# A change to a kernel

A Trainium2 kernel in Tile. Each change is traced through the code before it is run; then its result is given, and at the end why.

## The inputs

From the reference program:

~~~python
D_MODEL = 1024
BATCH = 1
SEQ = 512
DEPTH = 1
CONV_DIM = 512
CONV_WIDTH = 31
GLA_HEADS = 4
GLA_DK = 128
GLA_DV = 256
GLA_LOWRANK = 16
GLA_TAU = 16.0
GLA_CHUNK = 64
QK_DIM = GLA_HEADS * GLA_DK
V_DIM = GLA_HEADS * GLA_DV
N_BRANCH = 2
N_GROUPS = 4
EXPERTS_PER_GROUP = 8
N_EXPERTS = N_GROUPS * EXPERTS_PER_GROUP
TOP_K = 2
D_EXPERT = 512
EPS = 1e-6
N_MOD = 6
IN_SIZES = (2 * CONV_DIM, QK_DIM, QK_DIM, V_DIM, V_DIM, GLA_LOWRANK, N_BRANCH * D_MODEL)
IN_DIM = 2 * CONV_DIM + 2 * QK_DIM + 2 * V_DIM + GLA_LOWRANK + N_BRANCH * D_MODEL
kernel_name = "hybrid_conv_gla_hmoe_adaln_block"
_drawn_inputs = setup_inputs
def setup_inputs(seed: int = 0) -> dict:
    key = jax.random.key(seed)
    ks = jax.random.split(key, 32)
    f32 = jnp.float32
    L, D = DEPTH, D_MODEL
    def nrm(k, shape, scale):
        return jax.random.normal(k, shape, f32) * scale
    def gain(k, shape):
        return 1.0 + 0.05 * jax.random.normal(k, shape, f32)
    return {
        "x": jax.random.normal(ks[0], (BATCH, SEQ, D), f32),
        "c": jax.random.normal(ks[1], (BATCH, D), f32),
        "w_ada": nrm(ks[2], (L, D, N_MOD * D), 0.5 * D ** -0.5),
        "b_ada": nrm(ks[3], (L, N_MOD * D), 0.02),
        "g_norm1": gain(ks[4], (L, D)),
        "w_in": nrm(ks[5], (L, D, IN_DIM), D ** -0.5),
        "w_dw": nrm(ks[6], (L, CONV_WIDTH, 1, CONV_DIM), CONV_WIDTH ** -0.5),
        "b_dw": nrm(ks[7], (L, CONV_DIM), 0.02),
        "g_conv_ln": gain(ks[8], (L, CONV_DIM)),
        "b_conv_ln": nrm(ks[9], (L, CONV_DIM), 0.02),
        "w_conv_pw": nrm(ks[10], (L, CONV_DIM, D), CONV_DIM ** -0.5),
        "b_conv_pw": nrm(ks[11], (L, D), 0.02),
        "w_a2": nrm(ks[12], (L, GLA_LOWRANK, QK_DIM), GLA_LOWRANK ** -0.5),
        "b_a2": nrm(ks[13], (L, QK_DIM), 0.02),
        "g_gla_norm": gain(ks[14], (L, V_DIM)),
        "w_gla_o": nrm(ks[15], (L, V_DIM, D), V_DIM ** -0.5),
        "w_out": nrm(ks[16], (L, D, D), D ** -0.5),
        "g_norm2": gain(ks[17], (L, D)),
        "w_router_g": nrm(ks[18], (L, D, N_GROUPS), D ** -0.5),
        "b_router_g": nrm(ks[19], (L, N_GROUPS), 0.01),
        "w_router_e": nrm(ks[20], (L, D, N_EXPERTS), D ** -0.5),
        "b_router_e": nrm(ks[21], (L, N_EXPERTS), 0.01),
        "w1": nrm(ks[22], (L, N_EXPERTS, D, D_EXPERT), D ** -0.5),
        "w3": nrm(ks[23], (L, N_EXPERTS, D, D_EXPERT), D ** -0.5),
        "w2": nrm(ks[24], (L, N_EXPERTS, D_EXPERT, D), D_EXPERT ** -0.5),
        "w_ada_f": nrm(ks[25], (D, 2 * D), 0.5 * D ** -0.5),
        "b_ada_f": nrm(ks[26], (2 * D,), 0.02),
        "g_final": gain(ks[27], (D,)),
    }
def setup_inputs(seed=0):
    import zlib
    import numpy as np
    out = dict(_drawn_inputs(seed))
    spreads = {}
    factors = {'b_ada': 3.148,
     'g_norm1': 4.174,
     'b_dw': 8.0,
     'g_conv_ln': 6.823,
     'b_conv_ln': 23.778,
     'b_conv_pw': 23.677,
     'b_a2': 8.0,
     'g_gla_norm': 7.477,
     'g_norm2': 3.353,
     'b_router_g': 8.0,
     'b_router_e': 31.064}
    for name, (base, spread) in spreads.items():
        noise = np.random.default_rng([zlib.crc32(name.encode()), seed]).standard_normal(out[name].shape)
        drawn = base * np.exp(spread * noise) if base else spread * noise
        out[name] = __import__('jax').numpy.asarray(drawn.astype(out[name].dtype))
    for name, factor in factors.items():
        out[name] = (out[name] * factor).astype(out[name].dtype)
    return out
~~~

## The kernel

This version passes the check below. Parts that the changes do not touch are left out, as marked.

~~~python
from contextlib import ExitStack
import concourse.bass as bass
import concourse.tile as tile
from concourse import mybir
from concourse._compat import with_exitstack
from concourse.masks import make_identity
F32 = mybir.dt.float32
F32R = mybir.dt.float32r
BF16 = mybir.dt.bfloat16
I32 = mybir.dt.int32
U32 = mybir.dt.uint32
AF = mybir.ActivationFunctionType
ALU = mybir.AluOpType
PSUM = bass.MemoryType.PSUM
P = 128
S = 512
D = 1024
ND = D // P
NT = S // P
# ... lines 20 to 22 left out
H = 4
# ... lines 24 to 27 left out
NG = 4
EPG = 8
NE = NG * EPG
NR = NG + NE
NP = NE // 2
# ... lines 33 to 43 left out
CW = 256
LO_EVERY, LO_V = 2, 1
@with_exitstack
def kernel_body(ctx: ExitStack, tc: tile.TileContext, a, dbg=None):
    nc = tc.nc
    V, A, G, T, SY = nc.vector, nc.scalar, nc.gpsimd, nc.tensor, nc.sync
    def tt(out, in0, in1, op):
        V.tensor_tensor(out, in0, in1, op=op)
    def stt(out, in0, scalar, in1, op0, op1):
        V.scalar_tensor_tensor(out, in0, scalar, in1, op0=op0, op1=op1)
    def split(src, hi, lo):
        A.copy(hi, src)
        tt(lo, src, hi.bitcast(F32), ALU.subtract)
    cp = ctx.enter_context(tc.tile_pool(name="cp", bufs=1))
    ps = ctx.enter_context(tc.tile_pool(name="ps", bufs=1, space=PSUM))
    ctx.enter_context(tc.manual_schedule(engines={mybir.EngineType.SP}))
# ... lines 60 to 65 left out
    def tl(tag, name, shape=None, dt=F32):
        n, w = LOW.get(tag) or HIGH[tag]
        return (plo if tag in LOW else pa).tile([P, w] if shape is None else list(shape), dt, tag=tag, bufs=n, name=name)
    def bank(tag, name):
        n = {"mm": 4, "tr": 2, "g": 2}[tag]
        return ps.tile([P, 512], F32, tag=tag, bufs=n, name=name)
# ... lines 72 to 107 left out
    ident = cp.tile([P, P], F32, name="ident")
# ... lines 109 to 130 left out
    V.tensor_scalar(iota128, ii, 1.0, None, op0=ALU.add)
# ... lines 132 to 150 left out
    pt = bank("tr", "pt_c1")
    T.transpose(pt[:, 0:32], rows1, ident[0:32, 0:32])
    V.tensor_copy(cols1, pt[:, 0:32])
    cact = cp.tile([P, ND], F32, name="cact")
# ... lines 155 to 157 left out
    for t in range(NT):
        junk = tl("sr", f"junk{t}")
        A.activation(junk, xin[t], AF.Square, accum_out=ssx[:, t:t + 1])
    A.activation(rx, ssx, AF.Sqrt, bias=epsc, scale=1.0 / D)
# ... lines 162 to 164 left out
    uhi = cp.tile([P, ND, S], F32R, tag="U", bufs=2, name="uhi")
    ulo = cp.tile([P, ND, S], F32R, tag="U", bufs=2, name="ulo")
# ... lines 167 to 175 left out
    def passes(mm, o, ahi, alo, bhi, blo, first, last):
        mm(o, ahi, bhi, start=first, stop=False)
        mm(o, ahi, blo, start=False, stop=False)
        mm(o, alo, bhi, start=False, stop=last)
    for j in range(ND):
# ... lines 181 to 183 left out
        for k in range(ND):
# ... lines 185 to 187 left out
            else:
                stt(ac, w, cact[:, k:k + 1], ac, ALU.mult, ALU.add)
        px = bank("tr", f"px{j}")
        for t in range(NT):
            T.transpose(px[:, t * P:(t + 1) * P], xin[t][:, j * P:(j + 1) * P], ident)
        pc = bank("tr", f"pc{j}")
        for g in range(2):
            T.matmul(pc[:, g:g + 1], ac[:, g * P:(g + 1) * P], ones[:, 0:1], start=True, stop=True)
        ab = pa.tile([P, 2], F32, tag="ab", bufs=2, name=f"ab{j}")
        tt(ab, pc[:, 0:2], cols1[:, 8 + j:8 + j + 9:8], ALU.add)
        amul = pa.tile([P, 1], F32, tag="amul", bufs=2, name=f"amul{j}")
        stt(amul, ab[:, 1:2], 1.0, cols1[:, 24 + j:25 + j], ALU.add, ALU.mult)
        uf = tl("qk", f"uf{j}")
        A.activation(uhi[:, j, :], px, AF.Identity, bias=ab[:, 0:1], scale=amul)
        A.activation(uf, px, AF.Identity, bias=ab[:, 0:1], scale=amul)
        G.tensor_tensor(ulo[:, j, :], uf, uhi[:, j, :].bitcast(F32), op=ALU.subtract)
        whi = tl("hi", f"whi0_{j}", (P, 2, CW), F32R)
        wlo = tl("lo", f"wlo0_{j}", (P, 2, CW), F32R)
        A.copy(whi, wst[j])
        G.tensor_tensor(wlo, wst[j], whi.bitcast(F32), op=ALU.subtract)
        prods = [(acc0[i], whi[:, i // 2, i % 2 * P:(i % 2 + 1) * P], wlo[:, i // 2, i % 2 * P:(i % 2 + 1) * P]) for i in range(4)]
        prods.append((pa1, wa1h[:, j, :], wa1l[:, j, :]))
        for o, wh, wl in prods:
            T.matmul(o, wh, uhi[:, j, :], start=(j == 0), stop=False)
            T.matmul(o, wl, uhi[:, j, :], start=False, stop=False)
        for o, wh, wl in prods:
            T.matmul(o, wh, ulo[:, j, :], start=False, stop=(j == ND - 1))
    background, rate = [], [0]
    turn = [0]
    def low_part(lo, raw, hi):
        turn[0] += 1
        (V if turn[0] % LO_EVERY < LO_V else G).tensor_tensor(lo, raw, hi.bitcast(F32), op=ALU.subtract)
# ... lines 220 to 222 left out
    def after(ins, other):
        tc.add_manual_dep(raw_ins(ins), raw_ins(other).name, NOSYNC, reason="order")
    class stream:
        def __init__(self):
            self.first = True
        def mm(self, *args, **kw):
            ins = T.matmul(*args, **kw)
            if self.first and chain[0] is not None:
# ... lines 231 to 235 left out
    def piece(src, name):
        shape = list(src.shape)
        raw = tl("raw", "raw" + name, shape)
        SY.dma_start(raw, src)
        hi = tl("hi", "hi" + name, shape, F32R)
        lo = tl("lo", "lo" + name, shape, F32R)
        with tc.high_priority():
            A.copy(hi, raw)
            low_part(lo, raw, hi)
        for _ in range(rate[0]):
            if background:
                background.pop(0)()
        return hi, lo
    def feature_tile(w, f, uh, ul, evac, name):
        n = w.shape[1]
        so = stream()
        hi, lo = piece(w[:, :, f * P:(f + 1) * P], f"{name}{f}")
        o = bank("mm", f"fm{name}{f}")
        for k in range(n):
            passes(so.mm, o, hi[:, k, :], lo[:, k, :], uh(k), ul(k), k == 0, k == n - 1)
        so.end()
        evac(o)
    def feature_major(off, evac):
        for i in range(CW // P):
            feature_tile(w_in[:, :, off:off + CW], i, lambda k: uhi[:, k, :], lambda k: ulo[:, k, :],
                         lambda o, i=i: evac(i, o), f"w{off}_")
    def token_major(off, evac):
        so = stream()
        os = [bank("mm", f"tm{off}_{q}") for q in range(2)]
        for kh in range(2):
            hi, lo = piece(w_in[:, 4 * kh:4 * kh + 4, off:off + CW], f"w{off}_{kh}")
            for t in range(NT):
                oh = os[t // 2][:, (t % 2) * CW:(t % 2 + 1) * CW]
                us = slice(t * P, (t + 1) * P)
                for kk in range(4):
                    k = 4 * kh + kk
                    passes(so.mm, oh, uhi[:, k, us], ulo[:, k, us], hi[:, kk, :], lo[:, kk, :],
                           k == 0 and t % 2 == 0, k == ND - 1 and t % 2 == 1)
        so.end()
        for q in range(2):
            evac(q, os[q].rearrange("p (t f) -> p t f", t=2))
    cols2 = pa.tile([P, WID * NC], F32, name="cols2")
    pt = bank("tr", "pt_c2")
    T.transpose(pt[:, 0:WID * NC], rows2, ident[0:WID * NC, 0:WID * NC])
    V.tensor_scalar(cols2, pt[:, 0:WID * NC], 0.5, None, op0=ALU.mult)
    cols3 = plo.tile([P, 28], F32, name="cols3")
    pt = bank("tr", "pt_c3")
    T.transpose(pt[:, 0:28], rows3, ident[0:28, 0:28])
    V.tensor_copy(cols3, pt[:, 0:28])
    gq = plo.tile([P, ND], F32, name="gq")
    V.tensor_scalar(gq, cols3[:, 20:28], 0.25, None, op0=ALU.mult)
    bpwh = plo.tile([P, ND], F32, name="bpwh")
# ... lines 288 to 290 left out
    def conv_taps(ct):
        wc = lambda w: cols2[:, w * NC + ct:w * NC + ct + 1]
        V.tensor_scalar(y[ct], z[ct], wc(WID - 1), cols3[:, ct:ct + 1], op0=ALU.mult, op1=ALU.add)
        for w in range(WID - 2, -1, -1):
            s = WID - 1 - w
            stt(y[ct][:, s:], z[ct][:, 0:S - s], wc(w), y[ct][:, s:], ALU.mult, ALU.add)
    def gate(ct, pz, pg):
        sg = tl("tmp", f"sg{ct}")
        A.activation(sg, pg, AF.Tanh, scale=0.5)
        stt(z[ct], sg, 1.0, pz, ALU.add, ALU.mult)
    gate(0, acc0[0], acc0[2])
    gate(1, acc0[1], acc0[3])
    held = {}
# ... lines 304 to 309 left out
    split(a1, a1h, a1l)
    wa2h, wa2l = tl("yc", "wa2h", dt=F32R), tl("yc", "wa2l", dt=F32R)
    split(wa2, wa2h, wa2l)
    ez = [tl("sr", f"ez{i}", (P, 2, S)) for i in range(2)]
    mz = [tl("sr", f"mz{i}", (P, 2, S)) for i in range(2)]
    for t in range(NT):
        pz = bank("g", f"pz{t}")
        us = slice(t * P, (t + 1) * P)
        passes(T.matmul, pz, a1h[:, us], a1l[:, us], wa2h, wa2l, True, True)
# ... lines 319 to 322 left out
    for i in range(2):
        ln = A.activation(ez[i], ez[i], AF.Ln, bias=1.0)
        after(ln, exp)
        tt(mz[i], mz[i], ez[i], ALU.subtract)
    for t in range(NT):
        lgp = bank("g", f"lgp{t}")
        for h in range(H):
            T.matmul(lgp[:, h * P:(h + 1) * P], mz[t // 2][:, t % 2, h * P:(h + 1) * P], tri, start=True, stop=True)
# ... lines 331 to 334 left out
    def ev_q(base):
        def ev(i, o):
            for t in range(NT):
                A.activation(qb[t][:, base + i, :], o[:, t * P:(t + 1) * P], AF.Copy, scale=QSCALE)
        return ev
    def ev_k(base):
        def ev(i, o):
            for t in range(NT):
                A.copy(kb[t][:, base + i, :], o[:, t * P:(t + 1) * P])
# ... lines 344 to 350 left out
    def scores(t):
        b = held["b", t]
        at = tl("attn", f"attn{t}", (P, H, P))
        attn[t] = at
        pd = bank("g", f"pd{t}")
        for h in range(H):
            T.matmul(pd[:, h * P:(h + 1) * P], kb[t][:, h, :], qb[t][:, h, :], start=True, stop=True)
        tt(at, pd.rearrange("p (h i) -> p h i", h=H), ident.unsqueeze(1).to_broadcast([P, H, P]), ALU.mult)
        bf = b.rearrange("p h i -> p (h i)")
        kf = kb[t].rearrange("p h i -> p (h i)")
        qf = qb[t].rearrange("p h i -> p (h i)")
        for l in range(7):
            s = 1 << l
            m = H * P // (2 * s)
            half = lambda x: x.rearrange("p (m g s) -> p m g s", g=2, s=s)
            dd = tl("dd", f"dd{t}_{l}")
            ref = half(bf)[:, :, 0, s - 1:s].to_broadcast([P, m, s])
            tt(half(dd)[:, :, 0, :], ref, half(bf)[:, :, 0, :], ALU.subtract)
            tt(half(dd)[:, :, 1, :], half(bf)[:, :, 1, :], ref, ALU.subtract)
            A.activation(dd, dd, AF.Exp)
            mm = tl("mm", f"m{t}_{l}", (P, H, P))
            mf = mm.rearrange("p h i -> p (h i)")
            tt(half(mf)[:, :, 0, :], half(dd)[:, :, 0, :], half(kf)[:, :, 0, :], ALU.mult)
            tt(half(mf)[:, :, 1, :], half(dd)[:, :, 1, :], half(qf)[:, :, 1, :], ALU.mult)
            pl = bank("g", f"pl{t}_{l}")
# ... lines 376 to 388 stand in the diff
        def ev_v(q, o, c=c):
            for g in range(2):
                A.copy(vt[2 * q + g][:, c * CW:(c + 1) * CW], o[:, g, :])
        token_major(OFF_V + c * CW, ev_v)
    scores(0)
    scores(1)
    for c in range(4):
        def ev_r(q, o, c=c):
            th = tl("tmp", f"th{c}_{q}", (P, 2, CW))
            A.activation(th, o, AF.Tanh, scale=0.5)
            for g in range(2):
                stt(sr[2 * q + g][:, c * CW:(c + 1) * CW], th[:, g, :], 1.0, o[:, g, :], ALU.add, ALU.mult)
        token_major(OFF_R + c * CW, ev_r)
    st = pa.tile([P, H, DV], F32, name="st")
    def block(t):
        b = held["b", t]
        at = attn[t]
        po = [bank("tr", f"po{t}_{i}") for i in range(2)]
        if t > 0:
            eb = tl("eb", f"eb{t}", (P, H, P))
            A.activation(eb, b, AF.Exp)
            tt(eb, eb, qb[t], ALU.mult)
        for h in range(H):
            oh = po[h // 2][:, (h % 2) * DV:(h % 2 + 1) * DV]
            T.matmul(oh, at[:, h, :], vt[t][:, h * DV:(h + 1) * DV], start=True, stop=(t == 0))
            if t > 0:
                T.matmul(oh, eb[:, h, :], st[:, h, :], start=False, stop=True)
        if t + 1 < NT:
            kd = tl("kd", f"kd{t}", (P, H, P))
            tt(kd, b[:, :, P - 1:P].to_broadcast([P, H, P]), b, ALU.subtract)
            A.activation(kd, kd, AF.Exp)
            tt(kd, kd, kb[t], ALU.mult)
            pk = bank("g", f"pk{t}")
            for h in range(H):
                T.transpose(pk[:, h * P:(h + 1) * P], kd[:, h, :], ident)
            kt = tl("kt", f"kt{t}", (P, H, P))
            A.copy(kt.rearrange("p h i -> p (h i)"), pk)
            el = pa.tile([P, H], F32, tag="el", bufs=1, name=f"el{t}")
            A.activation(el, b[:, :, P - 1], AF.Exp)
            for i in range(2):
                pst = bank("g", f"pst{t}_{i}")
                for g in range(2):
                    h = 2 * i + g
                    T.matmul(pst[:, g * DV:(g + 1) * DV], kt[:, h, :], vt[t][:, h * DV:(h + 1) * DV], start=True, stop=True)
                    if t == 0:
                        V.tensor_copy(st[:, h, :], pst[:, g * DV:(g + 1) * DV])
                    else:
                        stt(st[:, h, :], st[:, h, :], el[:, h:h + 1], pst[:, g * DV:(g + 1) * DV], ALU.mult, ALU.add)
        so = pa.tile([P, H], F32, tag="so", bufs=2, name=f"so{t}")
        for h in range(H):
            jk = tl("tmp", f"jk{t}_{h}", (P, DV))
            A.activation(jk, po[h // 2][:, (h % 2) * DV:(h % 2 + 1) * DV], AF.Square, accum_out=so[:, h:h + 1])
        A.activation(so, so, AF.Sqrt, bias=epsc, scale=1.0 / DV)
        V.reciprocal(so, so)
        for h in range(H):
            fs = slice(h * DV, (h + 1) * DV)
            stt(sr[t][:, fs], po[h // 2][:, (h % 2) * DV:(h % 2 + 1) * DV], so[:, h:h + 1], sr[t][:, fs], ALU.mult, ALU.mult)
    for t in range(NT):
        block(t)
        if t + 2 < NT:
            scores(t + 2)
    oh = []
    for k in range(ND):
        if k < 4:
            x = tl("v", f"ohl{k}", (P, 2, S), F32R)
            oh.append((x[:, 0, :], x[:, 1, :]))
        else:
            oh.append((tl("qk", f"ohi{k}", dt=F32R), tl("qk", f"olo{k}", dt=F32R)))
        pt = bank("tr", f"pot{k}")
        for t in range(NT):
            T.transpose(pt[:, t * P:(t + 1) * P], sr[t][:, k * P:(k + 1) * P], ident)
# ... lines 460 to 501 stand in the diff
                cs = slice(i * 512, (i + 1) * 512)
                o = bank("tr", f"pr_{name}{i}")
                with tc.high_priority():
                    T.matmul(o, ones, acc[:, cs], start=True, stop=True)
                if gain is None:
# ... lines 507 to 520 stand in the diff
    s1 = tl("tmp", "csum")
    G.tensor_tensor(s1, y[0], y[1], op=ALU.add)
    G.tensor_tensor(s1, s1, y[2], op=ALU.add)
    G.tensor_tensor(s1, s1, y[3], op=ALU.add)
    pmean = bank("tr", "pmean")
    T.matmul(pmean, onesc, s1, start=True, stop=True)
    for ct in range(NC):
        tt(y[ct], y[ct], pmean, ALU.subtract)
    s2 = tl("tmp", "csq")
    A.activation(s2, y[0], AF.Square)
    for ct in range(1, NC):
        q = tl("tmp", f"sq{ct}")
        A.activation(q, y[ct], AF.Square)
        G.tensor_tensor(s2, s2, q, op=ALU.add)
    pvar = bank("tr", "pvar")
    T.matmul(pvar, onesc, s2, start=True, stop=True)
    rstd = tl("tmp", "rstd")
    A.activation(rstd, pvar, AF.Sqrt, bias=epsc)
    V.reciprocal(rstd, rstd)
    yhi, ylo = [], []
    for ct in range(NC):
        tt(y[ct], y[ct], rstd, ALU.mult)
        A.activation(y[ct], y[ct], AF.Silu, bias=cols3[:, 8 + ct:9 + ct], scale=cols3[:, 4 + ct:5 + ct])
        yhi.append(tl("zy", f"yhi{ct}", dt=F32R))
        ylo.append(tl("zy", f"ylo{ct}", dt=F32R))
        split(y[ct], yhi[ct], ylo[ct])
    yc = []
    for c in range(4):
        def ev_g0(i, o, c=c):
# ... lines 550 to 556 stand in the diff
        for i in range(2):
            f = 2 * c + i
            so = stream()
            o = bank("mm", f"pw{f}")
            ws = slice(i * P, (i + 1) * P)
            for k in range(NC):
                passes(so.mm, o, hi[:, k, ws], lo[:, k, ws], yhi[k], ylo[k], k == 0, k == NC - 1)
            so.end()
            q = tl("tmp", f"ypw{f}")
            A.activation(q, o, AF.Identity, bias=bpwh[:, f:f + 1], scale=0.5)
            stt(yc[f], yc[f], 1.0, q, ALU.add, ALU.mult)
    th1 = []
    for c in range(4):
        def ev_g1(i, o, c=c):
            th1.append(tl("zy", f"th1_{2 * c + i}"))
            A.activation(th1[-1], o, AF.Tanh, scale=0.5)
        feature_major(OFF_G + D + c * CW, ev_g1)
    w_go = a["w_gla_o"][0].rearrange("(k p) f -> p k f", p=P)
    mhi = cp.tile([P, ND, S], F32R, tag="U", bufs=2, name="mhi")
    mlo = cp.tile([P, ND, S], F32R, tag="U", bufs=2, name="mlo")
    def ev_m(f):
        def ev(o):
            stt(th1[f], th1[f], 1.0, o, ALU.add, ALU.mult)
            tt(yc[f], yc[f], th1[f], ALU.add)
            split(yc[f], mhi[:, f, :], mlo[:, f, :])
        return ev
    for f in range(ND):
        feature_tile(w_go, f, lambda k: oh[k][0], lambda k: oh[k][1], ev_m(f), "go")
    rate[0] = len(background)
    while background:
# ... lines 587 to 621 stand in the diff
        pl = bank("g", f"plg{name}")
# ... lines 623 to 646 stand in the diff
        tt(sq, ss2[:, t, 0:1], ss2[:, t, 1:2], ALU.add)
        A.activation(r2[:, t:t + 1], sq, AF.Sqrt, bias=epsc, scale=1.0 / D)
        V.reciprocal(r2[:, t:t + 1], r2[:, t:t + 1])
        lg = sm("lg", NG + NR)
        V.memset(lg[:, 0:NG], -BIG)
        stt(lg[:, NG:NG + NR], logits(f"t{t}"), r2[:, t:t + 1], const, ALU.mult, ALU.add)
        lm = sm("lm", NE)
        V.memset(lm, -BIG)
        gm = sm("gm", 8)
        V.max(out=gm, in_=lg[:, 0:2 * NG])
        gi = sm("gi", 8, U32)
        V.max_index(out=gi, in_max=gm, in_values=lg[:, 0:2 * NG])
        gf = sm("gf", 1)
        V.tensor_copy(gf, gi[:, 0:1])
        mk = sm("mk", NE, U32)
        V.tensor_scalar(mk, grp, gf, None, op0=ALU.is_equal)
        V.copy_predicated(lm, mk, lg[:, 2 * NG:2 * NG + NE])
        em = sm("em", 8)
        V.max(out=em, in_=lm)
        ei = sm("ei", 8, U32)
        V.max_index(out=ei, in_max=em, in_values=lm)
        ef = sm("ef", 2)
        V.tensor_scalar(ef, ei[:, 0:2], 1.0, None, op0=ALU.add)
        oh0 = sm("oh0", NE)
        V.tensor_scalar(oh0, iota128[:, 0:NE], ef[:, 0:1], None, op0=ALU.is_equal)
        oh1 = sm("oh1", NE)
        V.tensor_scalar(oh1, iota128[:, 0:NE], ef[:, 1:2], None, op0=ALU.is_equal)
        tt(ohs[:, t, :], oh0, oh1, ALU.add)
        pp = bank("g", f"pp{t}")
        for q in range(t):
            T.matmul(pp[:, 0:NE], onesb, ohs[:, q, :], start=(q == 0), stop=False)
        T.matmul(pp[:, 0:NE], strict, ohs[:, t, :], start=(t == 0), stop=True)
        ok = sm("ok", NE)
        stt(ok, pp[:, 0:NE], float(CAP), ohs[:, t, :], ALU.is_lt, ALU.mult)
        d = sm("d", NE)
        tt(d, pp[:, 0:NE], halves, ALU.add)
        tt(d, d, ok, ALU.mult)
        tt(sp[:, t, :], d[:, 0:NP], d[:, NP:NE], ALU.max)
        V.tensor_copy(posf[:, t, :], pp[:, 0:NE])
        ng = sm("ng", 1)
        V.tensor_scalar(ng, gm[:, 0:1], -1.0, None, op0=ALU.mult)
        eg = sm("eg", NG)
        sg = sm("sg", 1)
        A.activation(eg, lg[:, NG:2 * NG], AF.Exp, bias=ng, accum_out=sg)
        dv = sm("dv", 1)
        tt(dv, em[:, 1:2], em[:, 0:1], ALU.subtract)
        ed = sm("ed", 1)
        A.activation(ed, dv, AF.Exp)
        den = sm("den", 1)
        stt(den, ed, 1.0, sg, ALU.add, ALU.mult)
        w0 = sm("w0", 1)
        V.reciprocal(w0, den)
        w1 = sm("w1", 1)
        tt(w1, w0, ed, ALU.mult)
# ... lines 701 to 731 stand in the diff
        V.tensor_scalar(d, posf, base, None, op0=ALU.subtract)
        ok = px.tile([P, NT, NE], F32, tag="s_ok", name="s_ok" + name)
        V.tensor_scalar(ok, d, 0.0, None, op0=ALU.is_ge)
        tt(ok, ok, ohs, ALU.mult)
        lt = px.tile([P, NT, NE], F32, tag="s_lt", name="s_lt" + name)
        V.tensor_scalar(lt, d, float(CAP), None, op0=ALU.is_lt)
        tt(ok, ok, lt, ALU.mult)
# ... lines 739 to 766 stand in the diff
        for i in range(2):
            part = src[:, i * n // 2:(i + 1) * n // 2, :] if by_rows else src[:, :, i * w // 2:(i + 1) * w // 2]
            parts.append((half_slab(part.shape, f"{name}_{i}"), part))
        return parts
    def load(parts):
# ... lines 772 to 792 stand in the diff
            pw = bank("g", f"pw{name}{q}")
            for t in range(NT):
                T.matmul(pw[:, 0:1], sel2[:, t, q * P:(q + 1) * P].bitcast(F32), cols(q)[1][:, t], start=(t == 0), stop=(t == NT - 1))
            w = wk("wsl", f"wsl{name}{q}", [P, 1])
            V.tensor_copy(w, pw[:, 0:1])
            ws.append(w)
            pt = bank("tr", f"pbk{name}{q}")
            for t in range(NT):
                T.transpose(pt[:, t * P:(t + 1) * P], sel2[:, t, q * P:(q + 1) * P].bitcast(F32), ident)
            b = wk("back", f"back{name}{q}", [P, S], F32R)
            A.copy(b, pt)
            back.append(b)
        for q in range(n):
            w1 = [load(slab(wts(q, "w1", e), True, f"w1{name}{q}{e}")) for e in range(2)]
            w3 = [load(slab(wts(q, "w3", e), True, f"w3{name}{q}{e}")) for e in range(2)]
            w2 = [slab(wts(q, "w2", e), False, f"w2{name}{q}{e}") for e in range(2)]
            w2 = [load([w2[0][c], w2[1][c]]) for c in range(2)]
            for m, w in (("a", w1), ("b", w3)):
                o = bank("g", f"h{m}{name}{q}")
                for k in range(ND):
                    for e in range(2):
                        T.matmul(o[64 * e:64 * e + 64, :], xt[:, k, q * P + 64 * e:q * P + 64 * e + 64], w[e][k // 4][:, k % 4, :],
                                 start=(k == 0), stop=(k == ND - 1), tile_position=(0, 64 * e))
                if m == "a":
                    s1 = wk("s1", f"s1{name}{q}", [P, DE])
                    A.activation(s1, o, AF.Silu)
                else:
                    tt(s1, s1, o, ALU.mult)
            pt = bank("tr", f"pht{name}{q}")
            for f in range(4):
# ... lines 823 to 830 stand in the diff
                for f in range(4):
# ... lines 832 to 839 stand in the diff
                for c in range(2):
                    for t in range(NT):
                        o = bank("mm", f"pc{name}{t}{c}{q}")
                        cs = slice(c * 512, (c + 1) * 512)
                        for z in qs:
                            for i in range(2):
                                T.matmul(o, back[z][:, t * P:(t + 1) * P], res[z][:, i, cs],
                                         start=(z == qs[0] and i == 0), stop=(z == qs[-1] and i == 1))
# ... lines 848 to 854 stand in the diff
        slots("m")
        with tc.For_i(0, NP) as p:
            spc = px.tile([P, NT, 1], F32, tag="spc", name="spc")
            V.tensor_copy(spc, sp[:, :, bass.ds(p, 1)])
            wpc = px.tile([P, NT, 1], F32, tag="wpc", name="wpc")
# ... lines 860 to 869 stand in the diff
        tt(r3[:, t:t + 1], ss3[:, t, 0:1], ss3[:, t, 1:2], ALU.add)
        A.activation(r3[:, t:t + 1], r3[:, t:t + 1], AF.Sqrt, bias=epsc, scale=1.0 / D)
        V.reciprocal(r3[:, t:t + 1], r3[:, t:t + 1])
        for c in range(2):
            cs = slice(c * 512, (c + 1) * 512)
            stt(o[:, cs], hx[:, t, cs], r3[:, t:t + 1], afr[:, cs], ALU.mult, ALU.mult)
            (V if c == 0 else G).tensor_tensor(o[:, cs], o[:, cs], bfr[:, cs], op=ALU.add)
        SY.dma_start(a["out"][0, t * P:(t + 1) * P, :], o)
_INS = ["x", "c", "w_ada", "b_ada", "g_norm1", "w_in", "w_dw", "b_dw", "g_conv_ln", "b_conv_ln",
        "w_conv_pw", "b_conv_pw", "w_a2", "b_a2", "g_gla_norm", "w_gla_o", "w_out", "g_norm2",
        "w_router_g", "b_router_g", "w_router_e", "b_router_e", "w1", "w3", "w2",
        "w_ada_f", "b_ada_f", "g_final"]
def kernel(**inputs):
    import numpy as np
    import concourse.bacc as bacc
    from concourse.bass_utils import run_bass_kernel_spmd
    nc = bacc.Bacc("TRN2", target_bir_lowering=False, num_devices=1, dynamic_dma_scratch_size=1024)
    arrays, aps = {}, {}
    for name in _INS:
        v = np.ascontiguousarray(inputs[name])
        arrays[f"in_{name}"] = v
        aps[name] = nc.dram_tensor(f"in_{name}", v.shape, mybir.dt.from_np(v.dtype), kind="ExternalInput").ap()
    aps["out"] = nc.dram_tensor("out_0", (1, S, D), F32, kind="ExternalOutput").ap()
# ... lines 893 to 896 left out
~~~

## The check

Each version is built for the chip and then run in the instruction-level simulator with its race detector on. The run must end, and the outputs must be finite and agree with the reference within bounds. A version can fail by a data race, a semaphore race, a deadlock, NaN or inf, wrong values, a read of memory that it has not written, or a refusal by the build. The simulator fills memory that was never written with NaN and refuses most reads of bytes that still belong to an earlier tile. Tile gives a tile its slot at its first write; tiles of one tag take their slots in the order in which the code first writes them, while other ready work may be reordered; a deadlock over slots is found when the kernel is built. The race detector takes semaphore waits and drains, with what follows from them, as order. Queue order serves between TensorE's matmuls and transposes, except in the row-tile case below; on another engine it does not order a compute instruction's write after an earlier compute instruction's read, whatever the distance. It also counts as data races, when nothing orders them, two engines on one PSUM bank and 32-partition quadrant, reads included; two matmuls from different row tiles of one tiling mode into one bank and quadrant; and two Pool instructions in which different Q7 cores both read or both write the same 16 partitions, the cores being counted from each operand's start partition. A wait on an engine's compute instruction covers its earlier compute instructions. Most reads of SBUF or PSUM bytes last written under another tensor's name are refused, padding included.

## Change 1, to the kernel above

~~~diff
--- before.py
+++ after.py
@@ -376,13 +376,6 @@
             for h in range(H):
                 T.matmul(pl[:, h * P:(h + 1) * P], mm[:, h, :], mm[:, h, :], start=True, stop=True)
             V.copy_predicated(at, masks[l].unsqueeze(1).to_broadcast([P, H, P]), pl.rearrange("p (h i) -> p h i", h=H))
-    wr = cp.tile([P, ND, 64], F32, name="wr")
-    V.memset(wr, 0.0)
-    SY.dma_start(wr[:, :, 0:NG], a["w_router_g"][0].rearrange("(k p) e -> p k e", p=P))
-    SY.dma_start(wr[:, :, NG:NR], a["w_router_e"][0].rearrange("(k p) e -> p k e", p=P))
-    br = cp.tile([P, NR], F32, name="br")
-    SY.dma_start(br[:, 0:NG], a["b_router_g"].partition_broadcast(P).rearrange("p o e -> p (o e)"))
-    SY.dma_start(br[:, NG:NR], a["b_router_e"].partition_broadcast(P).rearrange("p o e -> p (o e)"))
     vt = [tl("v", f"v{t}") for t in range(NT)]
     sr = [tl("sr", f"sr{t}") for t in range(NT)]
     for c in range(4):
@@ -460,42 +453,42 @@
         A.activation(oh[k][0], pt, AF.Copy, scale=gq[:, k:k + 1])
         stt(oh[k][1], pt, gq[:, k:k + 1], oh[k][0].bitcast(F32), ALU.mult, ALU.subtract)
     pa_stack.close()
-    right = lambda n: tc.tile_pool(name=n, bufs=1, side="right", reuse_waits="tile")
-    prow = ctx.enter_context(right("prow"))
-    ga2r, bfr, afr = (prow.tile([P, D], F32, name=n) for n in ("ga2r", "bfr", "afr"))
-    pw_stack = ExitStack()
-    regions = {n: pw_stack.enter_context(right("pw" + n)) for n in ("rows", "wo0", "acc", "raw")}
-    def w4(region, tag, name, n=1, shape=(P, D), dt=F32):
-        return regions[region].tile(list(shape), dt, tag=tag, bufs=n, name=name)
+    pr = ctx.enter_context(tc.tile_pool(name="pr", bufs=1, side="right", reuse_waits="tile"))
+    ga2r, bfr, afr = (pr.tile([P, D], F32, name=n) for n in ("ga2r", "bfr", "afr"))
+    SLOTS = {"rows": 2, "wo0": 2, "wo1": 2, "raw8": 2}
+    def big(tag, name, shape, dt=F32):
+        return pr.tile(list(shape), dt, tag=tag, bufs=SLOTS[tag], name=name)
+    rows_ab = big("rows", "rows_ab", (P, 2, D))
+    rows_gs = big("rows", "rows_gs", (P, 2, D))
+    a2r, b2r, ga1r = rows_ab[:, 0], rows_ab[:, 1], rows_gs[:, 0]
     w_o = a["w_out"][0].rearrange("(k p) f -> p k f", p=P)
     wo = {}
-    def load_wo(c, k2):
-        raw = w4("raw", "raw", f"woraw{c}{k2}", 3, (P, 2, 512))
-        SY.dma_start(raw, w_o[:, 2 * k2:2 * k2 + 2, c * 512:(c + 1) * 512])
-        hi = w4(f"wo{c}", "h", f"wohi{c}{k2}", ND // 2, (P, 2, 512), F32R)
-        lo = w4(f"wo{c}", "l", f"wolo{c}{k2}", ND // 2, (P, 2, 512), F32R)
-        A.copy(hi, raw)
-        low_part(lo, raw, hi)
-        wo[c, 2 * k2] = hi[:, 0, :], lo[:, 0, :]
-        wo[c, 2 * k2 + 1] = hi[:, 1, :], lo[:, 1, :]
+    def load_wo(c, k4):
+        raw = big("raw8", f"woraw{c}{k4}", (P, 4, 512))
+        SY.dma_start(raw, w_o[:, 4 * k4:4 * k4 + 4, c * 512:(c + 1) * 512])
+        for i in range(2):
+            w = big(f"wo{i}", f"wo{c}{k4}{i}", (P, 2, 2, 512), F32R)
+            A.copy(w[:, 0], raw[:, 2 * i:2 * i + 2])
+            low_part(w[:, 1], raw[:, 2 * i:2 * i + 2], w[:, 0])
+            for e in range(2):
+                wo[c, 4 * k4 + 2 * i + e] = w[:, 0, e], w[:, 1, e]
     w_af = a["w_ada_f"].rearrange("(k p) f -> p k f", p=P)
     def ada_row(out, src, col, bias, gain, name):
-        state = {}
-        def step(k):
-            if k == 0:
-                state["acc"] = w4("acc", "acc", f"acc_{name}", 1)
-            acc = state["acc"]
-            w = w4("raw", "raw", f"aw_{name}{k}", 3)
-            SY.dma_start(w, src[:, k, col:col + D])
-            if k == 0:
-                V.tensor_scalar(acc, w, cact[:, 0:1], None, op0=ALU.mult)
-            else:
-                stt(acc, w, cact[:, k:k + 1], acc, ALU.mult, ALU.add)
+        acc = rows_gs[:, 1]
+        def step(k2):
+            w = big("raw8", f"aw_{name}{k2}", (P, 2, D))
+            SY.dma_start(w, src[:, 2 * k2:2 * k2 + 2, col:col + D])
+            for e in range(2):
+                k = 2 * k2 + e
+                if k == 0:
+                    V.tensor_scalar(acc, w[:, e], cact[:, 0:1], None, op0=ALU.mult)
+                else:
+                    stt(acc, w[:, e], cact[:, k:k + 1], acc, ALU.mult, ALU.add)
         def finish():
-            acc = state["acc"]
-            bt = w4("raw", "raw", f"bias_{name}", 3)
-            SY.dma_start(bt[0:1, :], bias)
-            tt(acc[0:1, :], acc[0:1, :], bt[0:1, :], ALU.add)
+            bt = tl("tmp", f"bias_{name}", (P, D // 2))
+            for i in range(2):
+                SY.dma_start(bt[32 * i:32 * i + 1, :], bias[:, i * 512:(i + 1) * 512])
+                tt(acc[0:1, i * 512:(i + 1) * 512], acc[0:1, i * 512:(i + 1) * 512], bt[32 * i:32 * i + 1, :], ALU.add)
             if gain is not None:
                 SY.dma_start(out, gain.partition_broadcast(P).rearrange("p o e -> p (o e)"))
             for i in range(2):
@@ -507,14 +500,13 @@
                     A.copy(out[:, cs], o)
                 else:
                     stt(out[:, cs], o, 1.0, out[:, cs], ALU.add, ALU.mult)
-        return [lambda k=k: step(k) for k in range(ND)] + [finish]
-    ga1r, a2r, b2r = (w4("rows", n, n) for n in ("ga1r", "a2r", "b2r"))
+        return [lambda k=k: step(k) for k in range(ND // 2)] + [finish]
     b_ada = lambda g: a["b_ada"][0:1, g * D:(g + 1) * D]
     b_af = a["b_ada_f"].rearrange("(o f) -> o f", o=1)
     background += ada_row(a2r, w_ada, 4 * D, b_ada(4), a["g_norm2"][0:1, :], "a2")
     background += ada_row(b2r, w_ada, 3 * D, b_ada(3), None, "b2")
     background += ada_row(ga1r, w_ada, 2 * D, b_ada(2), None, "ga1")
-    background += [lambda k2=k2: load_wo(0, k2) for k2 in range(ND // 2)]
+    background += [lambda k4=k4: load_wo(0, k4) for k4 in range(2)]
     background += ada_row(ga2r, w_ada, 5 * D, b_ada(5), None, "ga2")
     background += ada_row(bfr, w_af, 0, b_af[:, 0:D], None, "bf")
     background += ada_row(afr, w_af, D, b_af[:, D:2 * D], a["g_final"].rearrange("(o f) -> o f", o=1), "af")
@@ -550,7 +542,7 @@
             yc.append(tl("yc", f"yc{2 * c + i}"))
             A.activation(yc[-1], o, AF.Tanh, scale=0.5)
         feature_major(OFF_G + c * CW, ev_g0)
-    rate[0] = 3
+    rate[0] = 2
     w_pw = a["w_conv_pw"][0].rearrange("(k p) f -> p k f", p=P)
     for c in range(4):
         hi, lo = piece(w_pw[:, :, c * CW:(c + 1) * CW], f"pw{c}")
@@ -587,35 +579,44 @@
         background.pop(0)()
     plo_stack.close()
     pb = ctx.enter_context(tc.tile_pool(name="pb", bufs=1, reuse_waits="tile"))
-    u2hi = pb.tile([P, NT, D], F32R, name="u2hi")
-    u2lo = pb.tile([P, NT, D], F32R, name="u2lo")
     hx = pb.tile([P, NT, D], F32, name="hx")
-    for n in ("late", "wo1"):
-        regions[n] = pw_stack.enter_context(tc.tile_pool(name="pw" + n, bufs=1, reuse_waits="tile"))
-    for k2 in range(ND // 2):
-        load_wo(1, k2)
+    ohs = pb.tile([P, NT, NE], BF16, name="ohs")
+    comb = pb.tile([P, NT, NE], F32, name="comb")
+    posf = pb.tile([P, NT, NE], F32, name="posf")
+    sp = pb.tile([P, NT, NP], F32, name="sp")
+    wp = pb.tile([P, NT, NP], F32, name="wp")
+    ss2 = pb.tile([P, NT, 2], F32, name="ss2")
+    r2 = pb.tile([P, NT], F32, name="r2")
+    NW = 8
+    pslab = ctx.enter_context(tc.tile_pool(name="pslab", bufs=1, reuse_waits="tile"))
+    plate_stack = ExitStack()
+    plate = plate_stack.enter_context(tc.tile_pool(name="plate", bufs=1, reuse_waits="tile"))
+    def late(tag, name, n=1, shape=(P, 512), dt=F32):
+        return plate.tile(list(shape), dt, tag=tag, bufs=n, name=name)
+    for k4 in range(2):
+        load_wo(1, k4)
+    wr = late("wr", "wr", 1, (P, ND, 64))
+    V.memset(wr, 0.0)
+    SY.dma_start(wr[:, :, 0:NG], a["w_router_g"][0].rearrange("(k p) e -> p k e", p=P))
+    SY.dma_start(wr[:, :, NG:NR], a["w_router_e"][0].rearrange("(k p) e -> p k e", p=P))
+    br = late("br", "br", 1, (P, NR))
+    SY.dma_start(br[:, 0:NG], a["b_router_g"].partition_broadcast(P).rearrange("p o e -> p (o e)"))
+    SY.dma_start(br[:, NG:NR], a["b_router_e"].partition_broadcast(P).rearrange("p o e -> p (o e)"))
+    const = late("const", "const", 1, (P, NR))
     for t in range(NT):
         SY.dma_start(hx[:, t, :], a["x"][0, t * P:(t + 1) * P, :])
-    ohs = cp.tile([P, NT, NE], BF16, name="ohs")
-    comb = cp.tile([P, NT, NE], F32, name="comb")
-    posf = cp.tile([P, NT, NE], F32, name="posf")
-    sp = cp.tile([P, NT, NP], F32, name="sp")
-    wp = cp.tile([P, NT, NP], F32, name="wp")
-    ss2 = cp.tile([P, NT, 2], F32, name="ss2")
-    r2 = cp.tile([P, NT], F32, name="r2")
-    const = cp.tile([P, NR], F32, name="const")
     half_logits = {}
     def logits_half(row, c, name):
         pt = bank("tr", f"pu{name}{c}")
         for k in range(4):
-            T.transpose(pt[:, k * P:(k + 1) * P], row[:, (4 * c + k) * P:(4 * c + k + 1) * P], ident)
-        u2t = w4("late", "u2t", f"u2t{name}{c}", 2, (P, 4, P))
+            T.transpose(pt[:, k * P:(k + 1) * P], row[:, k * P:(k + 1) * P], ident)
+        u2t = late("u2t", f"u2t{name}{c}", 2, (P, 4, P))
         A.copy(u2t.rearrange("p k i -> p (k i)"), pt)
         pl = bank("g", f"pl{name}{c}")
         for k in range(4):
             e = k % 2
             T.matmul(pl[64 * e:64 * e + 64, 0:P], wr[:, 4 * c + k, :], u2t[:, k, :], start=(k < 2), stop=(k >= 2), tile_position=(0, 64 * e))
-        lh = w4("late", "lh", f"lh{name}{c}", 8, (P, P))
+        lh = late("lh", f"lh{name}{c}", 8, (P, P))
         V.tensor_copy(lh, pl[:, 0:P])
         half_logits[name, c] = lh
     def logits(name):
@@ -623,24 +624,21 @@
         for c in range(2):
             T.matmul(pl[:, 0:NR], half_logits[name, c], fold, start=(c == 0), stop=(c == 1))
         return pl[:, 0:NR]
-    v2 = {}
-    def out_half(t, c):
+    def out_pass(o, t, c, k):
         us = slice(t * P, (t + 1) * P)
-        o = bank("mm", f"wo{t}_{c}")
+        passes(T.matmul, o, mhi[:, k, us], mlo[:, k, us], wo[c, k][0], wo[c, k][1], k == 0, k == ND - 1)
+    def out_half(o, t, c):
         cs = slice(c * 512, (c + 1) * 512)
-        for k in range(ND):
-            passes(T.matmul, o, mhi[:, k, us], mlo[:, k, us], wo[c, k][0], wo[c, k][1], k == 0, k == ND - 1)
-        tmp = w4("late", "tmp", f"wot{t}_{c}", 2, (P, 512))
+        tmp = late("tmp", f"wot{t}_{c}", 2)
         tt(tmp, o, ga1r[:, cs], ALU.mult)
         tt(hx[:, t, cs], hx[:, t, cs], tmp, ALU.add)
-        if c == 0:
-            v2[t] = w4("late", "v2", f"v2_{t}", NT)
-        tt(v2[t][:, cs], hx[:, t, cs], a2r[:, cs], ALU.mult)
-        junk = w4("late", "tmp", f"sq2_{t}_{c}", 2, (P, 512))
+        v2 = late("v2", f"v2_{t}_{c}", 2)
+        tt(v2, hx[:, t, cs], a2r[:, cs], ALU.mult)
+        junk = late("tmp", f"sq2_{t}_{c}", 2)
         A.activation(junk, hx[:, t, cs], AF.Square, accum_out=ss2[:, t, c:c + 1])
-        logits_half(v2[t], c, f"t{t}")
+        logits_half(v2, c, f"t{t}")
     def small(n, w, name, dt=F32):
-        return regions["late"].tile([P, w], dt, tag="r_" + n, bufs=2, name=f"r_{n}{name}")
+        return late("r_" + n, f"r_{n}{name}", 2, (P, w), dt)
     def route(t):
         sm = lambda n, w, dt=F32: small(n, w, str(t), dt)
         sq = sm("sq", 1)
@@ -701,31 +699,42 @@
         V.tensor_scalar(comb[:, t, :], oh0, w0, None, op0=ALU.mult)
         stt(comb[:, t, :], oh1, w1, comb[:, t, :], ALU.mult, ALU.add)
         tt(wp[:, t, :], comb[:, t, 0:NP], comb[:, t, NP:NE], ALU.add)
-        stt(v2[t], v2[t], r2[:, t:t + 1], b2r, ALU.mult, ALU.add)
-        split(v2[t], u2hi[:, t, :], u2lo[:, t, :])
+        us = slice(t * P, (t + 1) * P)
+        for c in range(2):
+            cs = slice(c * 512, (c + 1) * 512)
+            v2 = late("v2", f"u2_{t}_{c}", 2)
+            stt(v2, hx[:, t, cs], r2[:, t:t + 1], a2r[:, cs], ALU.mult, ALU.mult)
+            tt(v2, v2, b2r[:, cs], ALU.add)
+            split(v2.rearrange("p (k i) -> p k i", k=4), mhi[:, 4 * c:4 * c + 4, us], mlo[:, 4 * c:4 * c + 4, us])
     for c in range(2):
-        logits_half(b2r, c, "b")
+        logits_half(b2r[:, c * 512:(c + 1) * 512], c, "b")
     tt(const, logits("b"), br, ALU.add)
-    for t in range(NT):
-        out_half(t, 0)
-    for t in range(NT):
-        out_half(t, 1)
+    o = [bank("mm", f"wo{t}_0") for t in range(NT)]
+    for k in range(ND):
+        for t in range(NT):
+            out_pass(o[t], t, 0, k)
+    for t in range(NT):
+        out_half(o[t], t, 0)
+    for t in range(NT):
+        o = bank("mm", f"wo{t}_1")
+        for k in range(ND):
+            out_pass(o, t, 1, k)
+        out_half(o, t, 1)
         route(t)
     pcn = bank("g", "pcn")
     for t in range(NT):
         T.matmul(pcn[:, 0:NE], onesb, ohs[:, t, :], start=(t == 0), stop=(t == NT - 1))
-    mx = cp.tile([P, 1], F32, name="mx")
+    mx = pb.tile([P, 1], F32, name="mx")
     V.tensor_reduce(mx, pcn[:, 0:NE], mybir.AxisListType.X, ALU.max)
-    lv = cp.tile([P, 8], F32, name="lv")
+    lv = pb.tile([P, 8], F32, name="lv")
     V.tensor_scalar(lv, lvs, mx, None, op0=ALU.is_lt)
-    nl = cp.tile([P, 1], F32, name="nl")
+    nl = pb.tile([P, 1], F32, name="nl")
     V.tensor_reduce(nl, lv, mybir.AxisListType.X, ALU.add)
-    nli = cp.tile([P, 1], I32, name="nli")
+    nli = pb.tile([P, 1], I32, name="nli")
     V.tensor_copy(nli, nl)
-    pw_stack.close()
+    plate_stack.close()
     px = ctx.enter_context(tc.tile_pool(name="px", bufs=1, reuse_waits="tile"))
-    pslab = ctx.enter_context(right("pslab"))
-    base = cp.tile([P, 1], F32, name="base")
+    base = pb.tile([P, 1], F32, name="base")
     V.memset(base, 0.0)
     def slots(name):
         d = px.tile([P, NT, NE], F32, tag="s_d", name="s_d" + name)
@@ -739,28 +748,19 @@
         tt(d, d, halves.unsqueeze(1).to_broadcast([P, NT, NE]), ALU.add)
         tt(d, d, ok, ALU.mult)
         tt(sp, d[:, :, 0:NP], d[:, :, NP:NE], ALU.max)
-    WORK = {"sel2": (1, 1024), "xt": (2, 2048), "back": (3, 512), "wsl": (4, 1), "s1": (2, 512), "ht": (2, 512),
-            "o": (2, 1024), "ohl": (2, 2048)}
+    WORK = {"sel2": (1, 1024), "back": (3, 512), "wsl": (4, 1), "s1": (2, 512), "ht": (2, 512), "o": (2, 512)}
     def wk(tag, name, shape, dt=F32):
         return px.tile(list(shape), dt, tag=tag, bufs=WORK[tag][0], name=name)
-    NW = 8
-    order = ["ohl", "ohl", "xt"]
-    ring = ["x"] * NW + ["u"] * 4
+    order = ["slab"] * NW + ["raw8"] * 2 + ["wo0"] * 2 + ["wo1"] * 2
+    ring = ["slab"] * NW + ["raw8"] * 2 + ["wo0"] * 2
     count = [0]
-    whole = [None]
     def half_slab(shape, name):
         i = count[0]
         count[0] += 1
-        if i < len(order):
-            return wk(order[i], name, shape)
-        if ring[(i - len(order)) % len(ring)] == "x":
+        tag = order[i] if i < len(order) else ring[(i - len(order)) % len(ring)]
+        if tag == "slab":
             return pslab.tile(list(shape), F32, tag="slab", bufs=NW, name=name)
-        if whole[0] is None:
-            w = cp.tile([P, 2] + list(shape[1:]), F32, tag="U", bufs=2, name=name)
-            whole[0] = w[:, 1]
-            return w[:, 0]
-        w, whole[0] = whole[0], None
-        return w
+        return big(tag, name, shape)
     def slab(src, by_rows, name):
         n, w = src.shape[1:]
         parts = []
@@ -772,21 +772,33 @@
         for tile_, part in parts:
             SY.dma_start(tile_, part)
         return [p[0] for p in parts]
-    def experts(n, cols, wts, name, one_by_one=False):
+    def experts(n, cols, wts, name, early=False, one_by_one=False):
         NSL = n * P
         sel2 = wk("sel2", "sel2" + name, [P, NT, 2 * P], F32R)
-        for q in range(n):
-            for t in range(NT):
+        for t in range(NT):
+            for q in range(n):
                 V.tensor_scalar(sel2[:, t, q * P:(q + 1) * P], iota128, cols(q)[0][:, t], None, op0=ALU.is_equal)
-        xt = wk("xt", "xt" + name, [P, ND, 2 * P])
-        for kk in range(ND // 2):
-            o = bank("tr", f"gx{name}{kk}")
+        xt = big("rows", "xt" + name, [P, ND, 2 * P])
+        gx = lambda kk: bank("mm" if early else "tr", f"gx{name}{kk}")
+        def gather(o, kk, t):
             for k2 in range(2):
                 k = 2 * kk + k2
+                us = slice(t * P, (t + 1) * P)
+                for u in (mhi, mlo):
+                    T.matmul(o[:, k2 * 256:k2 * 256 + NSL], u[:, k, us], sel2[:, t, 0:NSL],
+                             start=(t == 0 and k2 == 0 and u is mhi), stop=(t == NT - 1 and k2 == 1 and u is mlo))
+        if early:
+            os = [gx(kk) for kk in range(ND // 2)]
+            for t in range(NT):
+                for kk in range(ND // 2):
+                    gather(os[kk], kk, t)
+        for kk in range(ND // 2):
+            if early:
+                o = os[kk]
+            else:
+                o = gx(kk)
                 for t in range(NT):
-                    for u in (u2hi, u2lo):
-                        T.matmul(o[:, k2 * 256:k2 * 256 + NSL], u[:, t, k * P:(k + 1) * P], sel2[:, t, 0:NSL],
-                                 start=(t == 0 and u is u2hi), stop=(t == NT - 1 and u is u2lo))
+                    gather(o, kk, t)
             A.copy(xt[:, 2 * kk:2 * kk + 2, 0:NSL], o.rearrange("p (k s) -> p k s", k=2)[:, :, 0:NSL])
         back, ws, res = [], [], []
         for q in range(n):
@@ -823,8 +835,7 @@
                 T.transpose(pt[:, f * P:(f + 1) * P], s1[:, f * P:(f + 1) * P], ident)
             ht = wk("ht", f"ht{name}{q}", [P, 4, P])
             A.copy(ht.rearrange("p f s -> p (f s)"), pt)
-            ob = wk("o", f"o{name}{q}", [P, D])
-            ohl = wk("ohl", f"ohl{name}{q}", [P, 2, D], F32R)
+            ohl = big("wo1", f"ohl{name}{q}", [P, 2, D], F32R)
             for c in range(2):
                 o = bank("mm", f"po{name}{q}{c}")
                 cs = slice(c * 512, (c + 1) * 512)
@@ -832,8 +843,9 @@
                     for e in range(2):
                         T.matmul(o[64 * e:64 * e + 64, :], ht[:, f, 64 * e:64 * e + 64], w2[c][e][:, f, :],
                                  start=(f == 0), stop=(f == 3), tile_position=(0, 64 * e))
-                stt(ob[:, cs], o, ws[q], ga2r[:, cs], ALU.mult, ALU.mult)
-                split(ob[:, cs], ohl[:, 0, cs], ohl[:, 1, cs])
+                ob = wk("o", f"o{name}{q}{c}", [P, 512])
+                stt(ob, o, ws[q], ga2r[:, cs], ALU.mult, ALU.mult)
+                split(ob, ohl[:, 0, cs], ohl[:, 1, cs])
             res.append(ohl)
             if one_by_one or q == n - 1:
                 qs = [q] if one_by_one else list(range(n))
@@ -848,7 +860,7 @@
                         tt(hx[:, t, cs], hx[:, t, cs], o, ALU.add)
     for g in range(NP // 2):
         experts(2, lambda q: (sp[:, :, 2 * g + q:2 * g + q + 1], wp[:, :, 2 * g + q:2 * g + q + 1]),
-                lambda q, m, e: a[m][0, 2 * g + q + NP * e].rearrange("(k p) f -> p k f", p=P), f"g{g}_", g == NP // 2 - 1)
+                lambda q, m, e: a[m][0, 2 * g + q + NP * e].rearrange("(k p) f -> p k f", p=P), f"g{g}_", g == 0, g == NP // 2 - 1)
     more = nc.values_load(nli[0:1, 0:1], min_val=0, max_val=7)
     with tc.For_i(0, more):
         V.tensor_scalar(base, base, float(CAP), None, op0=ALU.add)
@@ -860,10 +872,10 @@
             V.tensor_copy(wpc, wp[:, :, bass.ds(p, 1)])
             experts(1, lambda q: (spc, wpc),
                     lambda q, m, e: a[m][0, bass.ds(p + NP * e, 1)].rearrange("e (k p) f -> p (e k) f", p=P), "m_")
-    ss3 = cp.tile([P, NT, 2], F32, name="ss3")
-    r3 = cp.tile([P, NT], F32, name="r3")
-    for t in range(NT):
-        o = wk("o", f"out{t}", (P, D))
+    ss3 = pb.tile([P, NT, 2], F32, name="ss3")
+    r3 = pb.tile([P, NT], F32, name="r3")
+    for t in range(NT):
+        o = big("rows", f"out{t}", (P, D))
         for c in range(2):
             cs = slice(c * 512, (c + 1) * 512)
             A.activation(o[:, cs], hx[:, t, cs], AF.Square, accum_out=ss3[:, t, c:c + 1])
~~~

### Trace

1. The hunks in order.
 - `wr`, `br` leave `cp`.
 - The right pools become one pool `pr`: three D rows, plus tags `rows`, `wo0`, `wo1`, `raw8`, two slots of 8 KiB each.
 - `load_wo` uses 8 KiB raws. `ada_row` accumulates in `rows_gs[:, 1]`, and its bias goes through a `tmp` tile at partitions 0 and 32.
 - Background steps and `rate` change.
 - `pb` takes the small tiles, and `pslab` opens before `plate`.
 - `logits_half` takes half rows, and the out passes for c=0 run k outermost.
 - The second norm's result goes into `mhi`/`mlo`.
 - `half_slab` draws from `slab`, `raw8`, `wo0`, `wo1`.
 - `xt` and the output tiles use `rows`, `ohl` uses `wo1`, `ob` is halved, and group 0 gathers early.

2. Space. `pr` is 12288 + 4·16384 = 77824 bytes. The old right pools held 12288 + 12288 + 32768 + 4096 + 12288 = 73728, so growth is 4096. `cp` loses 2048 (`wr`), 160 (`br`), 256 (`ohs`), 1024 (`comb`, `posf`), 512 (`sp`, `wp`), 64 (`ss2`, `r2`), 160 (`const`) and seven tiles of 32, or 4448. The conv phase is 352 bytes smaller.
 In the expert phase the old printed pools were 65536 (slabs) + 12288 + 49152 (`pb`) + about 61120 (`px`) + 32768 (`U`) + 4448. The new ones are 77824 + 65536 + 16384 + about 2256 + about 24256 + 32768, which is less. With `plate` (about 21.5 KiB) in place of `px` the sum is lower still. No overflow appears.

3. Does the norm's result overwrite `mhi` while it is still needed? `split(v2.rearrange("p (k i) -> p k i", k=4), mhi[:, 4 * c:4 * c + 4, us], ...)` writes only token columns `us` of tile t. `out_pass(o, t, 1, k)` for that t precedes `route(t)`, all c=0 passes come earlier, and the passes for t+1 read other columns. The gather reads `u[:, k, us]`: partition = token, column = feature k·128+i, exactly what was stored. This closes.

4. Gather flags. Each bank holds two column halves. The first matmul is t=0, k2=0, `mhi` with start. The k2=1 half at t=0 has clear bits and overwrites, `mlo` adds, and t=1..3 add. The early order keeps t outermost for each bank, so no second start wipes a partial sum. Four `mm` banks are held, and all earlier `mm` tiles have readers before them in the code. This closes.

5. Rows. `rows_gs` is first written by step 0 of `a2`, and `rows_ab` by its finish, so both slots are filled. `xtg0_` waits for one of them, last read in `route(3)` or `out_half`. Both reads come earlier in the code and need nothing from `xt`. `acc[0:1]` is added to only after the whole row is written, and `bt` is read only at the row just loaded. This closes.

6. The bias add at i=1: `tt(acc[0:1, ...], acc[0:1, ...], bt[32 * i:32 * i + 1, :], ALU.add)`. The two SBUF inputs start at partition 0 and partition 32. The Trainium skill's VectorE page says the compiler back end refuses a `tensor_tensor` whose SBUF inputs have different start partitions (NCC_IBIR297), and that such an instruction can hang with a later one. Tile makes the later VectorE instructions that could hang wait. The hang closes. The refusal stays open as a second fault, since it depends on whether the build runs that back end.

7. `load_wo(1, k4)` asks for two more slots of `wo0` and `wo1` before the c=0 passes are coded. The copies wait for the c=0 weights, and the passes that free them need only `mhi`, `mlo`, `wo[0, k]` and `mm` banks. SP has only two `raw8` loads here, then `wr`, `br`, `hx`. ScalarE is not under `manual_schedule`, so other ready work can go ahead. No cycle.

8. Expert slots, group 0. q=0 draws w1: 4, w3: 4, w2: 4, so indices 0..11: eight `slab`, two `raw8`, two `wo0`. q=1 starts at index 12. `order` gives 12 and 13 the tag `wo1`, both halves of w1 for e=0. Index 14, the first half of w1 for e=1, is `slab`.
 The code first writes `wo1` tiles in this order: the c=0 and then the c=1 weights, `ohlg0_0` (end of q=0), slab 12, slab 13, `ohlg0_1`. Can two slots serve that? `ohlg0_0` is read by the combine only under `q == n - 1`, since `one_by_one` is false for group 0. It keeps its slot through all of q=1, so slabs 12 and 13 must share the other slot.

9. What frees slab 12? Its last reader is k=3, e=0: `w[e][k // 4][:, k % 4, :]`. The loop runs k=0 e=0 (slab 12), k=0 e=1 (slab 14), k=1 e=0 (slab 12), and so on, all into one bank `o`.
 SP is in `manual_schedule`, so its DMAs keep the code's order 12, 13, 14. Slab 13's load waits for slab 12's release. Slab 14's load stands behind it. The k=0, e=1 matmul needs slab 14. The k=1..3 matmuls of e=0 follow it in one PSUM tile, and the release needs them.

10. Could the e=0 matmuls overtake the e=1 ones? They write partitions 0..63 and 64..127. Dependencies in PSUM are kept per bank, and two TensorE instructions on one bank get queue order, that is, the code's order without a semaphore. With that edge, k=1 e=0 cannot precede k=0 e=1. The cycle is: load 13 → release of 12 → k=3 e=0 → k=0 e=1 → load 14 → load 13. The only escape is a scheduler that drops the order between disjoint partitions of one bank. The printed lines do not settle that.

11. Later groups. From index 14 the ring has no `wo1`: 14..21 `slab`, 22, 23 `raw8`, 24, 25 `wo0`. `wo1` then serves only `ohl`, two per group, freed at each combine. The last group and the loop body use one at a time. After eight groups the count is 192, and (192 − 14) mod 12 = 10, so the loop body takes two `wo0`, eight `slab`, two `raw8`, one full ring. This closes, and only q=1 of group 0 is affected.

12. Weighing. The slot cycle in group 0 is found while the schedule is built, before any back-end check of the operands at partitions 0 and 32. It rests on queue order within one bank. The mixed start partitions rank second. The values, PSUM flags and space hold. The forecast is a deadlock over the `wo1` slots, with a pass possible if the two column halves may be reordered.

Verdict before the run: it deadlocks (chance of passing: 32 in 100).

### Result

The version deadlocked.

~~~text
DeadlockException: Deadlock detected!
Tile sel2g2__5466 (needed by I-5467, InstTensorScalarPtr from kernel.py::780) is waiting for a slot of tag 'sel2' of pool 'px' (bufs=1); all of that tag's slots are held by sel2g1__5118.
Tile w1g0_10_1_4976 (needed by I-4978, InstDMACopy from kernel.py::773) is waiting for a slot of tag 'wo1' of pool 'pr' (bufs=2); all of that tag's slots are held by ohlg0_0_4948, w1g0_10_0_4975.
If the tiles on a line above must be live at the same time, raise bufs= for their tag or give some of them another tag.
  line 905, in kernel: with tile.TileContext(nc) as tc:
~~~

## Trying a fix

Steps 8 to 10 found it: ohlg0_0_4948 and w1g0_10_0_4975 (index 12) hold both `wo1` slots, so w1g0_10_1_4976 (index 13) waits. Removing `wo1` from `order` leaves it to `ohl`. The mixed start partitions of step 6 are mended too.

~~~diff
--- before.py
+++ after.py
@@ -486,8 +486,8 @@
                     stt(acc, w[:, e], cact[:, k:k + 1], acc, ALU.mult, ALU.add)
         def finish():
-            bt = tl("tmp", f"bias_{name}", (P, D // 2))
             for i in range(2):
-                SY.dma_start(bt[32 * i:32 * i + 1, :], bias[:, i * 512:(i + 1) * 512])
-                tt(acc[0:1, i * 512:(i + 1) * 512], acc[0:1, i * 512:(i + 1) * 512], bt[32 * i:32 * i + 1, :], ALU.add)
+                bt = tl("tmp", f"bias_{name}{i}", (P, D // 2))
+                SY.dma_start(bt[0:1, :], bias[:, i * 512:(i + 1) * 512])
+                tt(acc[0:1, i * 512:(i + 1) * 512], acc[0:1, i * 512:(i + 1) * 512], bt[0:1, :], ALU.add)
             if gain is not None:
                 SY.dma_start(out, gain.partition_broadcast(P).rearrange("p o e -> p (o e)"))
@@ -752,5 +752,5 @@
     def wk(tag, name, shape, dt=F32):
         return px.tile(list(shape), dt, tag=tag, bufs=WORK[tag][0], name=name)
-    order = ["slab"] * NW + ["raw8"] * 2 + ["wo0"] * 2 + ["wo1"] * 2
+    order = ["slab"] * NW + ["raw8"] * 2 + ["wo0"] * 2
     ring = ["slab"] * NW + ["raw8"] * 2 + ["wo0"] * 2
     count = [0]
~~~

Each q now draws one full ring: eight `slab`, two `raw8`, two `wo0`. The q=1 loads wait only for q=0 matmuls, and `wo1` holds the two `ohl` tiles. After 192 draws the loop body starts on a ring boundary. No space total changes. The bias takes two short-lived `tmp` tiles in turn, both read at partition 0. A race or slot fault that the deadlock hid remains the main risk. Chance of passing: 80 in 100.

The patched version passed the check.

The run confirms that `order` without `wo1` removes the deadlock, and that the patched version passes; it was not run on a chip. The patch cures the slot fault for the check. It gives up the borrowing of `wo1` for the first two half slabs of q=1; of its two slots only one was free there, since `ohlg0_0` held the other. Two slots of its own for `ohl` would add 16384 bytes to the 218848 of the printed pools of the expert phase and pass the 229376 bytes of a partition, so another pool would have to shrink first. The bias hunk had no run alone, so it is not proven.

## Why change 1 failed

The rule, from the statement of the check, is that tiles of one tag are first written in code order, so `ohlg0_0`, a result kept until a later combine, takes its slot before the two borrowed half slabs and leaves them one slot between them. The kernel before change 1 was protected by `order = ["ohl", "ohl", "xt"]`: its borrowed `ohl` slots were indices 0 and 1, used up in q=0. The `sel2` line is likely downstream.

On a chip. The build stops while the instructions are being ordered, so no program exists and nothing reaches a chip.

The trace in hindsight. The forecast was right. Steps 8 and 9 decided it. Step 2's "about 2256" for the small `pb` tiles is false: 256 + 1024 + 512 + 64 + 224 = 2080 bytes. Its "about 21.5 KiB" for `plate` recounts to 21568 bytes, 21.1 KiB. Neither changes the space finding. Step 10 left the order of e=0 against e=1 in one bank open; the deadlock makes that order likely. Step 6's second point, `bt[32 * i:32 * i + 1, :]`, was not reached in the two builds shown here: the first build stopped at the deadlock, and the patched version reads both bias halves at partition 0. The `sel2` wait was not foreseen.

To carry over. When weight loads borrow slots of a tag that also holds results kept until a later combine, list that tag's first writes in code order, and check that, beside the results still held, each load finds a slot whose release needs no load queued behind it.
